# A change to a kernel

A Trainium2 kernel in raw Bass. Each change is traced through the code before it is run; then its result is given, and at the end why.

## The inputs

From the reference program:

~~~python
D_MODEL = 1024
BATCH = 1
SEQ = 1024
DEPTH = 1
DEC_BATCH = 8
DEC_SEQ = 16
PAST_LEN = 512
CHUNK = 64
Q_BLOCK = 128
MIX_DIM = D_MODEL
SSD_WIDTH = MIX_DIM // 2
SSD_HEADDIM = 64
SSD_HEADS = SSD_WIDTH // SSD_HEADDIM
SSD_GROUPS = 2
SSD_HPG = SSD_HEADS // SSD_GROUPS
SSD_STATE = 128
SSD_CONV = 4
SSD_CHUNK = CHUNK
SSD_CONV_DIM = SSD_WIDTH + 2 * SSD_GROUPS * SSD_STATE
DA_WIDTH = MIX_DIM - SSD_WIDTH
DA_DK = 64
DA_DV = 2 * DA_DK
DA_HEADS = DA_WIDTH // DA_DV
REL_BUCKETS = 32
REL_MAX_DIST = 128
D_FF = ((8 * D_MODEL // 3 + 127) // 128) * 128
FFN_CONV = 3
EPS = 1e-6
IN_DIM = SSD_WIDTH + SSD_CONV_DIM + SSD_HEADS + 3 * DA_WIDTH
SPLITS = [SSD_WIDTH,
          SSD_WIDTH + SSD_CONV_DIM,
          SSD_WIDTH + SSD_CONV_DIM + SSD_HEADS,
          SSD_WIDTH + SSD_CONV_DIM + SSD_HEADS + DA_WIDTH,
          SSD_WIDTH + SSD_CONV_DIM + SSD_HEADS + 2 * DA_WIDTH]
kernel_name = 'hybrid_ssd_diffattn_streaming_encoder_step'
~~~

The reference program's inputs, by name, type and shape:

~~~text
x_prompt: float32 [1, 1024, 1024]
x_sample: float32 [8, 16, 1024]
c_prompt: float32 [1, 1024]
c_sample: float32 [8, 1024]
cache_k: float32 [1, 8, 512, 4, 128]
cache_v: float32 [1, 8, 512, 4, 128]
state_ssm: float32 [1, 8, 8, 64, 128]
state_ssm_conv: float32 [1, 8, 3, 1024]
state_ffn_conv: float32 [1, 8, 2, 5632]
w_ada: float32 [1, 1024, 6144]
b_ada: float32 [1, 6144]
norm_mix_w: float32 [1, 1024]
w_in: float32 [1, 1024, 3080]
ssm_conv_w: float32 [1, 4, 1024]
ssm_conv_b: float32 [1, 1024]
ssm_dt_bias: float32 [1, 8]
ssm_a_log: float32 [1, 8]
ssm_d: float32 [1, 8]
ssm_norm_w: float32 [1, 512]
lambda_q1: float32 [1, 64]
lambda_k1: float32 [1, 64]
lambda_q2: float32 [1, 64]
lambda_k2: float32 [1, 64]
attn_subln_w: float32 [1, 128]
rel_bias: float32 [32, 4]
w_out: float32 [1, 1024, 1024]
norm_ffn_w: float32 [1, 1024]
w_up: float32 [1, 1024, 5632]
ffn_conv_w: float32 [1, 3, 5632]
ffn_conv_b: float32 [1, 5632]
w_down: float32 [1, 2816, 1024]
final_norm_w: float32 [1024]
~~~

## The kernel

This version passes the check below. Parts that the changes do not touch are left out, as marked.

~~~python
from contextlib import ExitStack
import numpy as np
import concourse.bass as bass
from concourse import mybir
F32 = mybir.dt.float32
F32R = mybir.dt.float32r
ALU = mybir.AluOpType
ACT = mybir.ActivationFunctionType
AX = mybir.AxisListType
P = 128
D = 1024
KT = D // P
SEQ, NB, TS, PAST = 1024, 8, 16, 512
T = SEQ + NB * TS
NT = T // P
NPT = SEQ // P
# ... lines 17 to 20 left out
NCOND = 1 + NB
# ... lines 22 to 25 left out
TG = 384
NG = T // TG
XB_W = 3 + SEQ + NB * (TS + 3)
def constants():
# ... lines 30 to 57 left out
    at, cols = 0, {}
    for k, v in c.items():
        cols[k] = (at, at + v.shape[1])
        at += v.shape[1]
    return np.concatenate([np.asarray(v, np.float32) for v in c.values()], 1), cols, onehot[0:32].astype(np.float32)
def build(nc, a, o):
# ... lines 64 to 69 left out
    gates_d = dram("gates_scratch", (2, NCOND, D))
    bias_d = dram("bias_scratch", (NH, 384))
    x2_d = dram("x2_scratch", (T, D))
# ... lines 73 to 95 left out
    WR = keep("weights_raw", [P, 3, D])
    WH = [keep(f"weights_hi{i}", [P, D], F32R) for i in range(3)]
    WL = [keep(f"weights_lo{i}", [P, D], F32R) for i in range(3)]
    xr_off = cursor[0]
    XR = keep("x_rows", [P, 2, D])
# ... lines 101 to 128 left out
    CROW = r("cond_rows", [NCOND, D])
    CROWS = r("cond_silu", [NCOND, D])
    VROW = r("vector_rows", [21, P])
    BROW = r("b_ada_rows", [48, P])
    SROW = r("ssm_conv_rows", [29, D])
# ... lines 134 to 144 left out
    ZT = at("z_T", [P, 4, T], R3)
    r = Region(R3, R4)
    UA = [r(f"w_ada_unit{i}", [P, D]) for i in range(4)]
    MRL = r("mod_rows_late", [P, 512])
    GR = at("gate_rows", [NCOND, 2, D], xr_off)
    r = Region(R4, top)
    XRAW = r("conv_in", [P, 2, XB_W])
# ... lines 152 to 157 left out
    XSQ = at("x_squares_unread", [P, 3, D], R4)
    TAILR = at("ssm_tail_rows", [27, D], xr_off)
# ... lines 160 to 190 left out
    PR = r("probs", [P, 2, 2, D])
    attn_off = r.off
    ATT = r("attn", [P, 2, D])
# ... lines 194 to 197 left out
    ATB = [r("attn_T_a", [P, D])]
    IDR = r("ident_r", [P, P], F32R)
    BIASP = at("bias_prompt", [P, NH, 256], R1)
    ATB.append(at("attn_T_b", [P, D], xr_off))
    KTS = at("k_cache_T", [P, 2, NH, 512], R1)
    r = Region(attn_off, attn_off + 8192)
    PSS = [r(f"probs_s{i}", [P, 528]) for i in range(2)]
    CSEL = r("combine", [P, 2, 64])
    ATS = r("attn_T_s", [P, 5, NH, 32])
    OB = r("o_rows_s", [P, P])
    r = Region(xr_off, xr_off + 8192)
    PX = r("probs_new", [P, NB, P])
    r = Region(xr_off + 4096, xr_off + 8192)
    QBD = r("q_blocks", [P, NH, NB, 32])
    YH = at("y_hi", [P, KT, T], R2, F32R)
    YL = at("y_lo", [P, KT, T], R1, F32R)
    r = Region(R4, top)
# ... lines 215 to 224 stand in the diff
    FH = r("h2_hi", [P, KT, NA], F32R)
    FL = r("h2_lo", [P, KT, NA], F32R)
    GT = r("g_T", [P, FT, NA])
    FFNC = r("ffn_conv_cols", [P, 2 * FT, 20])
    FTAIL = r("ffn_conv_tails", [P, 2 * FT, 2 + 2 * NB])
    GH = [r(f"g_hi{i}", [P, TG], F32R) for i in range(2)]
    GL = [r(f"g_lo{i}", [P, TG], F32R) for i in range(2)]
    ff = r.off
    UV = r("up_val", [P, 2, NA + 2])
    UG = r("up_gate", [P, 2, NA + 2])
    CV = r("val", [P, 2, NA])
    CG = r("gate", [P, NA])
    CGS = r("gate_silu", [P, NA])
    SQJ = at("squares_unread", [P, D], ff - 4 * TG * 4)
    YSQR = XR[:, 0, :]
# ... lines 240 to 246 left out
    YA = r("y_new", [P, 3, D])
    r = Region((top - 16384) // 32 * 32, top)
    N2 = r("x2_normed", [P, 2, D])
    N2R = [r("h2_raw", [P, 2, KT, P])]
    r = Region(KEEP_END, KEEP_END + 2 * KT * NA * 4)
    FNW = r("final_norm_rows", [P, D])
    FGS = r("gate_ffn_sample", [P, D])
# ... lines 254 to 257 left out
    FG = r("gate_ffn", [P, D])
    YT_ = r("y_tmp2", [P, 2, 512])
    FROWS = at("ffn_tail_rows", [18, 2 * DFF], h2b)
    ctx = ExitStack()
    with ctx:
        PS = ctx.enter_context(nc.psum_tensor("PS", [P, 8, 512], F32))
        sems = {}
        def sem(name):
            if name not in sems:
                sems[name] = ctx.enter_context(nc.semaphore(name))
            return sems[name]
# ... lines 269 to 273 left out
        def mark(ins, name):
            count[name] = count.get(name, 0) + 1
            ins.then_inc(sem(name), 1)
# ... lines 277 to 351 left out
        x_all = [a["x_prompt"][0, j * P:(j + 1) * P, :] for j in range(NPT)] + \
# ... lines 353 to 366 left out
        def _(sp):
# ... lines 368 to 389 left out
            setup(HB[:, 0, :], a["ssm_dt_bias"].to_broadcast([P, HS]))
            setup(HB[:, 1, :], a["ssm_a_log"].to_broadcast([P, HS]))
            setup(HB[:, 2, :], a["ssm_d"].to_broadcast([P, HS]))
            for i, n in enumerate(("lambda_q1", "lambda_k1", "lambda_q2", "lambda_k2")):
                setup(LQK[:, i, :], a[n].to_broadcast([P, DK]))
            ada_in(2)
            ada_in(3)
            def pair_in(i):
                sp.wait_ge(sem("ada_used"), 4 + max(0, i - 1))
                c0 = LATE_SECTIONS[i // 4] * D
                for t in range(2):
                    k = 2 * (i % 4) + t
                    sp.dma_start(UA[2 * (i % 2) + t][:, :], a["w_ada"][0, k * P:(k + 1) * P, c0:c0 + D])\
# ... lines 403 to 417 left out
        def _(pe):
# ... lines 419 to 567 left out
            def ssd_in(j):
                cols = slice(j * P, (j + 1) * P)
# ... lines 570 to 579 left out
                for k in range(4):
                    turn(PS[:, 0, k * P:(k + 1) * P], XBC[:, k, cols])
                for k in range(4):
                    turn(PS[:, 1, k * P:(k + 1) * P], ZT[:, k, cols])
                for g in range(2):
                    turn(PS[:, 2, g * P:(g + 1) * P], XBC[:, 4 + g, cols])
                for g in range(2):
                    pe.matmul(PS[:, 2, (2 + g) * P:(3 + g) * P], XBC[:, 4 + g, cols], XBC[:, 6 + g, cols],
                              start=True, stop=True)
                for h in range(HS):
                    mm = pe.matmul(PS[:, 3 + h // 4, (h % 4) * P:(h % 4 + 1) * P],
                                   DTA[:, j, h:h + 1].to_broadcast([P, P]), C("upto_p" if j < NPT else "upto_s"),
                                   start=True, stop=True)
                mm.then_inc(sem("ssd_in"), 1)
            def ssd_out(j):
                cols = slice(j * P, (j + 1) * P)
# ... lines 596 to 602 left out
                if 1 <= j < NPT:
                    for g in range(2):
                        mm = pe.matmul(PS[:, 6, g * 256:(g + 1) * 256], XBC[:, 6 + g, cols],
# ... lines 606 to 671 left out
            def yn_turn(j):
# ... lines 673 to 675 left out
                for k in range(4):
                    mm = turn(PS[:, 3 + 4 * (j % 2), k * P:(k + 1) * P], ZT[:, k, j * P:(j + 1) * P])
# ... lines 678 to 793 left out
            def o_sum(i):
# ... lines 795 to 798 left out
                for q in range(4):
                    h, j = divmod(4 * i + q, NT)
                    row = h * NPT + TILE_ORDER.index(j) if j < NPT else NH * NPT
                    mm = pe.matmul(PS[:, 6 + i % 2, q * P:(q + 1) * P], EL[:, row:row + 1].to_broadcast([P, P]), ident,
                                   start=False, stop=q == 3)
                mm.then_inc(sem("o_sum"), 1)
            for g in range(3):
                for f in range(KT):
# ... lines 807 to 811 left out
                    if f < 4:
                        pe.wait_ge(*((sem("yz_lo"), 1) if g == 0 else (sem("yz_lo_late"), g)))
                    else:
                        pe.wait_ge(sem("yo_lo"), ((f - 4) * T + (g + 1) * TG - 1) // 512 + 1)
                    for jj in range(3):
                        for half in range(2):
                            if f == 0 and g >= 1:
                                pe.wait_ge(sem("mix_out"), 6 * (g - 1) + 2 * jj + half + 1)
                            lhs = slice((3 * g + jj) * P, (3 * g + jj + 1) * P)
                            ws = slice(half * 512, (half + 1) * 512)
                            out = PS[:, 2 * jj + half, :]
                            pe.matmul(out, YH[:, f, lhs], WH[n % 3][:, ws], start=(f == 0), stop=False)
                            pe.matmul(out, YH[:, f, lhs], WL[n % 3][:, ws], start=False, stop=False)
                            mm = pe.matmul(out, YL[:, f, lhs], WH[n % 3][:, ws], start=False, stop=(f == KT - 1))
# ... lines 826 to 838 left out
            pe.wait_ge(sem("mix_out"), 18)
# ... lines 840 to 856 left out
            def turn_late(jj):
# ... lines 858 to 862 left out
                for half in range(2):
                    for k in range(4):
                        src = XR[:, jj % 2, (4 * half + k) * P:(4 * half + k + 1) * P]
                        mm = turn(PS[:, 6 + half, k * P:(k + 1) * P], src)
                    mm.then_inc(sem("h_turned"), 1)
            for s, (kind, grp, i) in enumerate(MIXED):
# ... lines 869 to 877 left out
                gg, f = divmod(i, FT)
                gg += 2 * grp
# ... lines 880 to 882 left out
                for jj in range(3):
                    for half in range(2):
                        if f == 0 and gg >= 1:
                            pe.wait_ge(sem("down_out"), 6 * (gg - 1) + 2 * jj + half + 1)
                        lhs = slice(jj * P, (jj + 1) * P)
                        ws = slice(half * 512, (half + 1) * 512)
# ... lines 889 to 909 left out
        def _(ve):
# ... lines 911 to 925 left out
            def setup_cols():
# ... lines 927 to 929 left out
                ch(ve.tensor_reduce(LAM[:, 0:1], LQK[:, 0, :], AX.X, ALU.add))
                ch(ve.tensor_reduce(LAM[:, 1:2], LQK[:, 2, :], AX.X, ALU.add))
# ... lines 932 to 937 left out
            def ada_out(c):
                ve.wait_ge(sem("ada_summed"), c + 1)
                k0 = 4 * (c % 2)
                out(ve.tensor_tensor(SCOL[:, c // 2, k0:k0 + 4, :],
                                     PS[:, 6 + c % 2, 0:4 * NCOND].rearrange("p (k c) -> p k c", k=4),
                                     BCOL[:, 4 * c:4 * c + 4].unsqueeze(2).to_broadcast([P, 4, NCOND]), ALU.add),
# ... lines 944 to 958 left out
            def scale_cols(dst, sec, v0):
                ch(ve.scalar_tensor_tensor(out=dst[:, :, :], in0=SCOL[:, sec, :, :], scalar=1.0,
                                           in1=VCOL[:, v0:v0 + 8].unsqueeze(2).to_broadcast([P, KT, NCOND]),
# ... lines 962 to 964 left out
            def norm_tiles(n0, tiles, A, sh, nbuf, raw, banks, part=None):
                def raw_tile(jj):
                    for half in range(2):
# ... lines 968 to 982 left out
                        else:
                            for k in range(4):
                                d3 = dst[:, k, :].rearrange("p (b t) -> p b t", b=NB)
                                s3 = src[:, k * P:(k + 1) * P].rearrange("p (b t) -> p b t", b=NB)
                                sc = A[:, k0 + k, 1:NCOND].unsqueeze(2).to_broadcast([P, NB, TS])
                                shf = SCOL[:, sh, k0 + k, 1:NCOND].unsqueeze(2).to_broadcast([P, NB, TS])
# ... lines 989 to 994 left out
                for jj in range(first, end):
                    ve.wait_ge(sem("h_sd"), n0 + jj + 1)
                    ch(ve.reciprocal(STAT[:, 16 + jj:17 + jj], STAT[:, jj:jj + 1]))
                    out(ve.tensor_scalar(nbuf[:, jj % 2, :], XR[:, jj % 2, :], STAT[:, 16 + jj:17 + jj], None, ALU.mult),
# ... lines 999 to 1008 left out
            def late_out(s):
# ... lines 1010 to 1014 left out
                else:
                    out(ve.tensor_tensor(SCOL[:, s, :, :], PS[:, 6, 0:KT * NCOND].rearrange("p (k c) -> p k c", k=KT),
                                         BCOL[:, 8 * s + 8:8 * s + 16].unsqueeze(2).to_broadcast([P, KT, NCOND]),
                                         ALU.add), "ada_sum_out")
            for g in range(NG):
                if g == 2:
                    x4 = XIN[:, NPT, :, :].rearrange("p k (b t) -> p k b t", b=NB)
                    ch(ve.tensor_tensor(x4, x4, AM[:, :, 1:NCOND].unsqueeze(3).to_broadcast([P, KT, NB, TS]), ALU.mult))
                    out(ve.tensor_tensor(x4, x4, SCOL[:, 0, :, 1:NCOND].unsqueeze(3).to_broadcast([P, KT, NB, TS]), ALU.add),
# ... lines 1024 to 1030 left out
            out(ve.tensor_tensor(WDTL[:, :, :], WDT[:, :, :], WDTH[:, :, :].bitcast(F32), ALU.subtract), "wdt_split")
            for c in range(8):
                X = XRAW[:, c % 2, :]
                smp = X[:, 3 + SEQ:XB_W].rearrange("p (b t) -> p b t", b=NB)
                if c >= 2:
                    again(ve, "tails")
                mark(ve.memset(X[:, 0:3], 0.0), "dve_step")
# ... lines 1038 to 1043 left out
                for t in range(4):
                    w = SSMC[:, c, t:t + 1]
                    pi, si = X[:, t:t + SEQ], smp[:, :, t:t + TS]
# ... lines 1047 to 1058 left out
                mark(ve.tensor_copy(TAIL[:, c, 0:3], X[:, SEQ:SEQ + 3]), "dve_step")
# ... lines 1060 to 1068 left out
            ch(ve.tensor_tensor(DT[:, :, :], PS[:, 7, 0:NT * HS].rearrange("p (j h) -> p j h", j=NT),
                                HB[:, 0, :].unsqueeze(1).to_broadcast([P, NT, HS]), ALU.add))
# ... lines 1071 to 1076 left out
            ch(ve.scalar_tensor_tensor(out=DTA[:, :, :], in0=DT[:, :, :], scalar=-1.0,
                                       in1=HB[:, 3, :].unsqueeze(1).to_broadcast([P, NT, HS]),
                                       op0=ALU.mult, op1=ALU.mult))
            out(ve.tensor_copy(XD2[0][:, :].rearrange("p (h n) -> p h n", h=HS),
                               DTA[:, NPT, :].unsqueeze(2).to_broadcast([P, HS, HP])), "dve_once")
            ch(ve.tensor_tensor(LAM[:, 2:3], LAM[:, 1:2], LAM[:, 0:1], ALU.subtract))
# ... lines 1083 to 1093 left out
            def ssd_tile_in(j):
# ... lines 1095 to 1099 left out
                for h in range(HS):
                    ins = ve.tensor_scalar(seg[:, h, :], PS[:, 3 + h // 4, (h % 4) * P:(h % 4 + 1) * P],
                                           SM[:, j * 16 + h:j * 16 + h + 1], 0.0, ALU.subtract, ALU.min)
                    mark(ins, "dve_step" if h < HS - 1 else "seg")
                xs = heads(PS[:, 0, :])
                mark(ve.tensor_tensor(heads(XD[:, :]), xs, DT[:, j, :].unsqueeze(2).to_broadcast([P, HS, HP]), ALU.mult),
                     "xd")
                mark(ve.tensor_tensor(heads(YX[:, :]), xs, HB[:, 2, :].unsqueeze(2).to_broadcast([P, HS, HP]), ALU.mult),
# ... lines 1108 to 1111 left out
                for g in range(2):
                    ins = ve.tensor_tensor(s4[:, g, :, :], s4[:, g, :, :],
                                           CBM[:, g, :].unsqueeze(1).to_broadcast([P, 4, P]), ALU.mult)
                    mark(ins, "dve_step" if g == 0 else "ssd_m")
                again(ve, "ssd_read")
            def ssd_tile_out(j):
# ... lines 1118 to 1120 left out
                if j >= 1:
                    mark(ve.tensor_tensor(heads(Y2[:, :]), heads(PS[:, 6, :]),
                                          ESM[:, j * 16:j * 16 + 8].unsqueeze(2).to_broadcast([P, HS, HP]), ALU.mult),
                         "dve_step")
                if 1 <= j < NPT:
                    ve.wait_ge(sem("cd_exp"), j + 1)
                    mark(ve.tensor_tensor(heads(HT[:, :]), heads(HT[:, :]),
                                          CD[:, j % 2, :].unsqueeze(2).to_broadcast([P, HS, HP]), ALU.mult), "dve_step")
# ... lines 1129 to 1138 left out
                out(ve.tensor_tensor(ZT[:, :, j * P:(j + 1) * P], YX[:, :].rearrange("p (k n) -> p k n", k=4),
                                     ZT[:, :, j * P:(j + 1) * P], ALU.mult), "ssd_y")
# ... lines 1141 to 1154 left out
            for pr in range(4):
                if pr % 2 == 0:
                    if pr:
                        ve.wait_ge(sem("h_add"), pr)
                    out(ve.tensor_tensor(SEG[:, 1, :, :], BC2[0][:, pr // 2, :].unsqueeze(1).to_broadcast([P, NB, P]),
                                         C("inblk").unsqueeze(2).to_broadcast([P, NB, P]), ALU.mult), "b_blocks")
                h0 = H0[pr].rearrange("p (b n) -> p b n", b=NB)
                mark(ve.tensor_tensor(h0, h0, ESM[:, 144 + pr * NB:144 + (pr + 1) * NB].unsqueeze(2)
                                      .to_broadcast([P, NB, P]), ALU.mult), "dve_step")
# ... lines 1164 to 1175 left out
            def y_rows(j):
                for g in range(2):
                    y = ZT[:, 2 * g:2 * g + 2, j * P:(j + 1) * P]
                    mark(ve.tensor_scalar(y, y, SSY[:, 2 * j + g:2 * j + g + 1], None, ALU.mult),
                         "dve_step" if g == 0 else "yn")
            def y_cols(j):
                ve.wait_ge(sem("yn_turned"), j + 1)
                mark(ve.tensor_tensor(ZT[:, :, j * P:(j + 1) * P], PS[:, 3 + 4 * (j % 2), :].rearrange("p (k n) -> p k n", k=4),
                                      VCOL[:, 16:20].unsqueeze(2).to_broadcast([P, 4, P]), ALU.mult), "y_cols")
# ... lines 1185 to 1211 left out
            ch(ve.tensor_tensor(BIASP[:, :, P:2 * P], BIASP[:, :, P:2 * P],
                                C("future").unsqueeze(1).to_broadcast([P, NH, P]), ALU.add))
            ch(ve.tensor_copy(BH[:, :, :], BIASP[:, :, :]))
            out(ve.tensor_tensor(BL[:, :, :], BIASP[:, :, :], BH[:, :, :].bitcast(F32), ALU.subtract), "dve_once")
# ... lines 1216 to 1229 left out
            for s in range(NBK + 1):
                if s < NBK:
                    h, i = blocks[s]
                    W = (i + 1) * P
                    for m in range(2):
# ... lines 1235 to 1238 left out
                        mark(ve.tensor_reduce(MX[:, 2 * (s % 2) + m:2 * (s % 2) + m + 1], PSF[:, c0:c0 + W], AX.X,
# ... lines 1240 to 1274 left out
            keys_out(0)
            for b in range(NB):
                ve.wait_ge(sem("scores_s"), b + 1)
                s0 = (2 + 2 * (b % 2)) * 512
                S = PSF[:, s0:s0 + PAST + TS]
                ch(ve.tensor_tensor(S[:, PAST - P:], S[:, PAST - P:], BIASS[:, :], ALU.add))
                if b >= 2:
                    ve.wait_ge(sem("exp_s"), b - 1)
                out(ve.tensor_reduce(MX[:, b % 2:b % 2 + 1], S, AX.X, ALU.max, negate=True), "row_max_s")
                if b + 1 < NB:
                    keys_out(b + 1)
                weights(b)
                if b >= 1:
                    o_rows(b - 1)
# ... lines 1289 to 1297 stand in the diff
                mark(ve.tensor_tensor(SQ[:, i % 4, :], o_c, o_c, ALU.mult), "o_sq")
            YLF = YL[:, :, :].rearrange("p k t -> p (k t)")
            YHF = YH[:, :, :].rearrange("p k t -> p (k t)")
            def o_normed(i):
                if i < 4:
                    ve.wait_ge(sem("o_sum"), NT)
                else:
                    ve.wait_ge(sem("yo_lo"), i - 3)
                mark(ve.scalar_tensor_tensor(out=SQ[:, i % 4, :], in0=OTF[:, i * 512:(i + 1) * 512],
                                             scalar=VCOL[:, 20:21], in1=RST[:, i, :],
                                             op0=ALU.mult, op1=ALU.mult), "yo_raw")
            def o_low(i):
                ve.wait_ge(sem("yo_hi"), i + 1)
                c0 = 4 * T + i * 512
                mark(ve.tensor_tensor(YLF[:, c0:c0 + 512], SQ[:, i % 4, :], YHF[:, c0:c0 + 512].bitcast(F32),
                                      ALU.subtract), "yo_lo")
            ve.wait_ge(*once("o_rstd"))
            for i in range(NT + 2):
                if i < NT:
                    o_normed(i)
                if i >= 2:
                    o_low(i - 2)
# ... lines 1320 to 1326 stand in the diff
                    if b >= 2:
                        again(ve, added)
                    mark(ve.tensor_tensor(tmp[:, b % 2, :], PS[:, b, :], gates[b // 2][:, (b % 2) * 512:(b % 2 + 1) * 512],
                                          ALU.mult), read)
                    if b >= 1:
                        add(b - 1)
                add(5)
                again(ve, added)
            ve.wait_ge(sem("gm_in"), 32)
            for g in range(3):
                def mix_done(b):
                    if b < 5:
                        ve.wait_ge(sem("out_bank"), 5 * g + b + 1)
                    else:
                        ve.wait_ge(sem("out_used"), (g + 1) * KT)
# ... lines 1342 to 1348 stand in the diff
                        ch(ve.tensor_copy(FFNC[:, half * FT:(half + 1) * FT, :],
                                          PS[:, 6 + half, 0:FT * 20].rearrange("p (c n) -> p c n", c=FT)))
            norm_tiles(0, list(range(6)), AF, 2, N2, N2R[0], BANKS_2, 1)
            def late_normed(jj):
                ve.wait_ge(sem("h_sd"), 6 + jj + 1)
                ch(ve.reciprocal(STAT[:, 16 + jj:17 + jj], STAT[:, jj:jj + 1]))
                out(ve.tensor_scalar(XR[:, jj % 2, :], XR[:, jj % 2, :], STAT[:, 16 + jj:17 + jj], None, ALU.mult),
                    "normed")
            def parts(grp, buf, shift):
                if grp == 0:
                    return (buf[:, shift:shift + NA],)
                s = buf[:, 2 + 256:2 + 256 + NB * (TS + 2)].rearrange("p (b t) -> p b t", b=NB)
                return buf[:, shift:shift + 256], s[:, :, shift:shift + TS]
            def halo(grp, buf, c):
# ... lines 1363 to 1413 left out
            def late_raw(jj):
                def inc(ins, half):
                    out(ins, "h_raw")
                for half in range(2):
# ... lines 1418 to 1423 left out
                    for k in range(4):
# ... lines 1425 to 1427 left out
                        else:
                            d3 = dst[:, k, :].rearrange("p (b t) -> p b t", b=NB)
                            s3 = src[:, k * P:(k + 1) * P].rearrange("p (b t) -> p b t", b=NB)
                            ch(ve.tensor_tensor(d3, s3, AF[:, k0 + k, 1:NCOND].unsqueeze(2).to_broadcast([P, NB, TS]),
                                                ALU.mult))
                            ins = ve.tensor_tensor(d3, d3, SCOL[:, 2, k0 + k, 1:NCOND].unsqueeze(2)
                                                   .to_broadcast([P, NB, TS]), ALU.add)
                        if k < 3:
                            mark(ins, "dve_step")
                    again(ve, "dve_step")
                    out(ins, "h_raw")
            def down_sum(gg):
                def down_done(b):
                    if b < 5:
                        ve.wait_ge(sem("down_bank"), 5 * gg + b + 1)
# ... lines 1443 to 1449 stand in the diff
                    ve.wait_ge(sem("y_sd"), 3 * gg + jj + 1)
                    ch(ve.reciprocal(STAT[:, 32 + jj:33 + jj], STAT[:, 36 + jj:37 + jj]))
                    out(ve.scalar_tensor_tensor(out=YA[:, jj, :], in0=YA[:, jj, :], scalar=STAT[:, 32 + jj:33 + jj],
                                                in1=FNW[:, :], op0=ALU.mult, op1=ALU.mult), "y_final")
            def w_lo(n):
                if n >= NU or not lo_on_dve(n):
                    return
                ve.wait_ge(sem("w_hi"), n + 1)
                mark(ve.tensor_tensor(WL[n % 3][:, :], WR[:, n % 3, :], WH[n % 3][:, :].bitcast(F32), ALU.subtract),
                     "w_lo_dve")
            late_raw(0)
            late_raw(1)
            late_normed(2)
            late_raw(2)
# ... lines 1464 to 1483 left out
        def _(ac):
# ... lines 1485 to 1489 left out
            def load(dst, src, name):
                dma_count[name] = dma_count.get(name, 0) + 16
                ac.dma_start(dst, src).then_inc(sem(name), 16)
            def of_samples(i):
                return bass.AP(gates_d.tensor, (i * NCOND + 1) * D, [[D, NB], [0, TS], [1, D]])
# ... lines 1495 to 1501 left out
            for j in range(NT):
                load(XIN[:, j, :, :], x_all[j].rearrange("p (k n) -> p k n", k=KT), f"x_in{j // 3}")
            ac.wait_ge(sem("cond_in"), 48)
            out(ac.activation(CROWS[:, :], CROW[:, :], ACT.Silu), "act_once")
            for g in range(3):
# ... lines 1507 to 1511 left out
                mark(ac.activation(STAT[:, 3 * g:3 * g + 3], STAT[:, 48 + 3 * g:51 + 3 * g], ACT.Sqrt, bias=C("eps"),
                                   scale=1.0 / D), "x_sd")
# ... lines 1514 to 1519 left out
            def norm_tiles(n0, tiles, src, nbuf, raw, hi, step_at=None):
                N = len(tiles)
                def fetch(jj):
                    load(XR[:, jj % 2, :], src(tiles[jj]), f"xr_in{jj % 2}")
# ... lines 1524 to 1529 left out
                def tile(jj):
# ... lines 1531 to 1533 left out
                    ch(ac.activation(nbuf[:, jj % 2, :], XR[:, jj % 2, :], ACT.Square, accum_out=STAT[:, 48 + jj:49 + jj]))
                    out(ac.activation(STAT[:, jj:jj + 1], STAT[:, 48 + jj:49 + jj], ACT.Sqrt, bias=C("eps"),
                                      scale=1.0 / D), "h_sd")
# ... lines 1537 to 1551 left out
            for g in range(NG):
                n = 3 if g < 2 else 2
                cols = slice(g * TG, g * TG + n * P)
                for k in range(KT):
                    ac.wait_ge(sem("mod_rows"), KT * g + k + 1)
                    mark(ac.activation(HH[:, k, cols].rearrange("p (j n) -> p j n", j=n), XIN[:, 3 * g:3 * g + n, k, :],
# ... lines 1558 to 1560 left out
            load(GR[:, 0, :], a["b_ada"][:, 2 * D:3 * D].to_broadcast([NCOND, D]), "wdt_in")
            load(GR[:, 1, :], a["b_ada"][:, 5 * D:6 * D].to_broadcast([NCOND, D]), "wdt_in")
            load(WDT[:, :, :], a["w_in"][0, :, 1536:1544].rearrange("(k p) n -> p k n", p=P), "wdt_in")
            def in_rows_out(n, g):
# ... lines 1565 to 1567 left out
                if n >= 8:
                    mark(ac.activation(ZT[:, n - 8, g * TG:(g + 1) * TG], src, ACT.Silu), "proj_out")
# ... lines 1570 to 1602 left out
            def h0_load(pr):
                load(H0[pr].rearrange("p (b n) -> p b n", b=NB), h0_d[pr * P:(pr + 1) * P, :, :], f"h0_in{pr}")
            ac.wait_ge(*once("sums_out"))
            out(ac.activation(ESM[:, :], SM[:, :], ACT.Exp), "act_once")
            def ssd_squares(j):
                ac.wait_ge(sem("ssd_y"), j + 1)
                for g in range(2):
                    ch(ac.activation(YSQ[:, :, :], ZT[:, 2 * g:2 * g + 2, j * P:(j + 1) * P], ACT.Square,
                                     accum_out=SSY[:, 2 * j + g:2 * j + g + 1]))
            for j in range(NT):
# ... lines 1613 to 1623 left out
                mark(ac.activation(ZT[:, :, j * P:(j + 1) * P], PS[:, 1, :].rearrange("p (k n) -> p k n", k=4), ACT.Copy),
# ... lines 1625 to 1634 left out
            for n in range(12, 24):
# ... lines 1636 to 1641 left out
                for g in range(NG):
# ... lines 1643 to 1645 left out
                    cols = slice(g * TG, (g + 1) * TG)
                    if i < 0:
                        ins = ac.activation(QT[:, n - 12, cols], src, ACT.Copy, scale=DK ** -0.5)
                    elif i < 4:
                        ins = ac.activation(KTT[:, i, cols], src, ACT.Copy)
                    else:
                        ins = ac.activation((TMPA if i % 2 == 0 else TMPB)[:, cols], src, ACT.Copy)
                    mark(ins, "proj_out")
            phase_end(ac, "proj_qkv")
            def kc_load(b):
                load(KC[:, b % 2, :, :], a["cache_k"][0, b].rearrange("(k p) h n -> p k (h n)", p=P), f"kc_in{b % 2}")
            def vc_load(b):
                load(VC[b % 2][:, :, :], a["cache_v"][0, b].rearrange("(k p) h n -> p k (h n)", p=P), f"vc_in{b % 2}")
# ... lines 1659 to 1731 left out
                if b >= 1:
                    attn_out(b - 1)
            attn_out(NB - 1)
            ac.wait_ge(sem("attn_s_T"), NB + 1)
            o_out(NB - 1)
            phase_end(ac, "attn_sample")
            YHF = YH[:, :, :].rearrange("p k t -> p (k t)")
            def y_hi(g):
                cols = slice(g * TG, (g + 1) * TG)
                mark(ac.activation(YH[:, 0:4, cols], ZT[:, :, cols], ACT.Copy), "y_hi")
            def o_ln(i):
                ac.wait_ge(sem("o_sum"), i + 1)
                mark(ac.activation(RST[:, i, :], PS[:, 6 + i % 2, :], ACT.Ln, bias=C("eps"), scale=1.0 / DV), "o_ln")
            def o_hi(i):
# ... lines 1746 to 1751 stand in the diff
                for i in range(3 * f, 3 * f + 3):
                    o_ln(i)
                if f >= 1:
                    w_hi(N_OUT0 + f + 2)
                if f < 2:
                    y_hi(f + 1)
            again(ac, "o_ln")
            mark(ac.activation(RST[:, :, :], RST[:, :, :], ACT.Exp, scale=-0.5), "act_once")
            for i in range(NT):
                o_hi(i)
                if i in (1, 5):
                    w_hi(N_OUT0 + 5 + i // 4)
            x2_tile = lambda j: x2_d[j * P:(j + 1) * P, :]
            for g in range(3):
                for f in range(KT):
                    if g or f >= 5:
                        w_hi(N_OUT0 + g * KT + f + 2)
                    if (g, f) == (0, 4):
                        ac.wait_ge(sem("yo_lo"), NT)
# ... lines 1771 to 1786 stand in the diff
                                ac.wait_ge(sem(f"rows_out{jj}"), 16)
                            ac.wait_ge(*once("ffn_turned"))
                        norm_tiles(0, list(range(6)), x2_tile, N2, N2R[0], FH[0], step_at=(1, 2, 4, 7).index(f))
            def last_norm(gg, tiles):
                for jj in range(3):
                    j = tiles[3 * gg + jj]
                    ac.wait_ge(sem("y_sum"), 2 * (j + 1))
                    ch(ac.activation(YSQR, YA[:, jj, :], ACT.Square, accum_out=STAT[:, 44 + jj:45 + jj]))
                    out(ac.activation(STAT[:, 36 + jj:37 + jj], STAT[:, 44 + jj:45 + jj], ACT.Sqrt, bias=C("eps"),
                                      scale=1.0 / D), "y_sd")
            for part in range(4, 8):
                norm_tiles(0, list(range(6)), x2_tile, N2, N2R[0], FH[0], step_at=part)
            for jj in range(3):
                ac.wait_ge(sem(f"rows_out{jj}"), 48)
            def late_fetch(jj):
                load(XR[:, jj % 2, :], x2_tile(6 + jj), f"xr_in{jj % 2}")
            def late_stats(jj):
                ac.wait_ge(sem(f"xr_in{jj % 2}"), dma_count[f"xr_in{jj % 2}"])
                junk = SQJ[:, :] if jj < 2 else YT_[:, :, :].rearrange("p a n -> p (a n)")
                ch(ac.activation(junk, XR[:, jj % 2, :], ACT.Square, accum_out=STAT[:, 48 + jj:49 + jj]))
                out(ac.activation(STAT[:, jj:jj + 1], STAT[:, 48 + jj:49 + jj], ACT.Sqrt, bias=C("eps"),
                                  scale=1.0 / D), "h_sd")
            def late_split(jj):
                ac.wait_ge(sem("h_raw"), 2 * (6 + jj + 1))
                mark(ac.activation(FH[1][:, :, jj * P:(jj + 1) * P], N2R[1][:, jj % 2, :, :], ACT.Copy), "h_hi")
            def g_hi(grp, i):
                d = DN0[grp] + i
                if d >= 2:
                    ac.wait_ge(sem("down_used"), d - 1)
                gg, f = divmod(i, FT)
                ac.wait_ge(sem("gated"), FT * grp + f + 1)
                mark(ac.activation(GH[i % 2][:, :], GT[:, f, gg * TG:(gg + 1) * TG], ACT.Copy), "g_hi")
# ... lines 1819 to 1847 left out
            for s, (kind, grp, i) in enumerate(MIXED):
# ... lines 1849 to 1880 left out
                if (kind, grp) == ("d", 0):
                    if i == 1:
                        ac.wait_ge(sem("h_turned"), 2 * (6 + 1))
                        late_fetch(2)
                    if i in SPLIT_AT:
                        late_split(SPLIT_AT.index(i))
                    if i == 2:
                        late_stats(2)
                    if i == SPLIT_AT[2]:
                        load(FG[:, :], gates_d[1, 0:1, :].to_broadcast([P, D]), "fg_in")
                        load(FNW[:, :], a["final_norm_w"].rearrange("(o d) -> o d", o=1).to_broadcast([P, D]), "fg_in")
                        load(FGS[:, :], of_samples(1), "fg_in")
                        for jj in range(3):
                            load(YA[:, jj, :], x2_tile(jj), f"rows_in{jj}")
                    if i in (FT, 2 * FT - 1):
                        last_norm((i - FT) // (FT - 1), range(6))
                    if i == FT + 12:
                        for jj in range(3):
                            ac.wait_ge(sem(f"rows_out{jj}"), 16 * (3 + 1))
                            load(YA[:, jj, :], x2_tile(3 + jj), f"rows_in{jj}")
                if s == MIXED.index(("u", 1, 2 * FT - 1)) + 2:
                    silu(1, FT - 1)
                if (kind, grp, i) == ("d", 1, 8):
                    for jj in range(3):
                        ac.wait_ge(sem(f"rows_out{jj}"), 16 * (3 + 2))
                        load(YA[:, jj, :], x2_tile(6 + jj), f"rows_in{jj}")
            last_norm(2, range(9))
            phase_end(ac, "ffn")
        @block.gpsimd
        def _(gp):
            def w_lo(n):
                if n >= NU:
                    return
                if lo_on_dve(n):
                    return
                gp.wait_ge(sem("w_hi"), n + 1)
                mark(gp.tensor_tensor(WL[n % 3][:, :], WR[:, n % 3, :], WH[n % 3][:, :].bitcast(F32), ALU.subtract), "w_lo")
            def store(dst, src, name):
                gp.dma_start(dst, src).then_inc(sem(name), 16)
            gp.wait_ge(*once("bias_vec"))
            store(bias_d[:, :], BVEC[:, :], "bias_out")
            gp.wait_ge(sem("bias_out"), 16)
# ... lines 1923 to 1925 left out
            def norm_tile(n0, jj, raw, hi, lo):
                gp.wait_ge(sem("h_hi"), n0 + jj + 1)
                c0 = jj * P
                mark(gp.tensor_tensor(lo[:, :, c0:c0 + P], raw[:, jj % 2, :, :],
                                      hi[:, :, c0:c0 + P].bitcast(F32), ALU.subtract), "h_lo")
            for g in range(NG):
                n = 3 if g < 2 else 2
                cols = slice(g * TG, g * TG + n * P)
                for k in range(KT):
                    gp.wait_ge(sem("mod_hi"), KT * g + k + 1)
                    mark(gp.tensor_tensor(HL[:, k, cols].rearrange("p (j n) -> p j n", j=n), XIN[:, 3 * g:3 * g + n, k, :],
                                          HH[:, k, cols].bitcast(F32).rearrange("p (j n) -> p j n", j=n), ALU.subtract),
                         "mod_lo")
            gp.wait_ge(sem("mod_hi"), 3 * KT + 1)
            mark(gp.tensor_tensor(HL[:, :, SEQ:T], XIN[:, NPT, :, :], HH[:, :, SEQ:T].bitcast(F32), ALU.subtract), "mod_lo")
            for n in range(12):
                w_lo(n + 2)
                if n in (1, 3):
                    gp.wait_ge(sem("ada_sum_out"), 4 + n // 2 + 1)
                    store(gates_d[n // 2], GR[:, n // 2, :], "gates_out")
            gp.wait_ge(*once("tail_rows"))
            store(o["ssm_conv_prompt"][0, 0], TAILR[0:3, :], "tails_stored")
            store(o["ssm_conv_sample"][0].rearrange("b t c -> (b t) c"), TAILR[3:27, :], "tails_stored")
            gp.wait_ge(sem("tails_stored"), 32)
            def store_state():
                gp.wait_ge(*once("state_rows"))
                store(o["ssm_prompt"][0, 0].rearrange("(q h) p n -> (h p) q n", q=4),
                      Y2[:, :].rearrange("p (q n) -> p q n", q=4), "state_stored")
            for j in range(NT):
                mask = C("upto_p" if j < NPT else "upto_s").unsqueeze(1).to_broadcast([P, 2, P])
# ... lines 1956 to 1962 left out
                mark(gp.tensor_tensor(XDE2[j % 2][:, :].rearrange("p (h n) -> p h n", h=HS),
                                      XD2[j % 2][:, :].rearrange("p (h n) -> p h n", h=HS),
                                      ESM[:, j * 16 + 8:j * 16 + 16].unsqueeze(2).to_broadcast([P, HS, HP]), ALU.mult),
# ... lines 1966 to 1969 left out
            for pr in range(4):
                gp.wait_ge(sem("h_new"), pr + 1)
                store(hs_d[pr * P:(pr + 1) * P, :, :], H0[pr].rearrange("p (b n) -> p b n", b=NB), "h_stored")
# ... lines 1973 to 1975 left out
            store(BREV3[:, :, :], bass.AP(bias_d.tensor, 0, [[1, P], [384, 3], [1, 256]]), "bias_in")
            store(BREV1[:, :], bass.AP(bias_d.tensor, 3 * 384, [[1, P], [1, 256]]), "bias_in")
            for h in range(NH):
                for m in range(2):
                    r0 = 32 * h + TS * m
                    store(BREVS[r0:r0 + TS, :], bass.AP(bias_d.tensor, h * 384 + 112, [[1, TS], [1, 144]]), "bias_in")
            kp_d = o["k_prompt"][0, 0].rearrange("(j p) h n -> p j h n", p=P)
            ks_d = o["k_sample"][0].rearrange("b t h n -> (b t) h n")
            for n in range(12, 24):
                w_lo(n + 2)
                h = n - 18
                if 0 <= h < NH:
                    gp.wait_ge(sem("kv_rows"), h + 1)
                    rows = (TMPA if h % 2 == 0 else TMPB)[:, :].rearrange("p (j n) -> p j n", j=NT)
                    store(kp_d[:, :, h, :], rows[:, 0:NPT, :], f"k_stored{h % 2}")
                    store(ks_d[:, h, :], rows[:, NPT, :], f"k_stored{h % 2}")
            gp.wait_ge(sem("k_stored0"), 64)
            gp.wait_ge(sem("k_stored1"), 64)
            phase_end(gp, "proj_qkv")
            store(o["v_prompt"][0, 0].rearrange("(j p) h n -> p j (h n)", p=P), VTOK[:, 0:NPT, :], "v_stored")
            store(o["v_sample"][0].rearrange("b t h n -> (b t) (h n)"), VTOK[:, NPT, :], "v_stored")
            gp.wait_ge(sem("v_stored"), 32)
            phase_end(gp, "attn_prompt")
            phase_end(gp, "attn_sample")
            def x2_store(g):
# ... lines 2001 to 2013 stand in the diff
                        x2_store(g - 1)
            x2_store(2)
            for jj in range(6):
                norm_tile(0, jj, N2R[0], FH[0], FL[0])
            y_rows = [o["y_prompt"][0, j * P:(j + 1) * P, :] for j in range(NPT)] + \
                     [o["y_sample"].rearrange("b t d -> (b t) d")]
            def y_store(gg):
                for jj in range(3):
                    j = 3 * gg + jj
                    gp.wait_ge(sem("y_final"), j + 1)
                    store(y_rows[j], YA[:, jj, :], f"rows_out{jj}")
            def g_lo(grp, i):
                gp.wait_ge(sem("g_hi"), DN0[grp] + i + 1)
                gg, f = divmod(i, FT)
                mark(gp.tensor_tensor(GL[i % 2][:, :], GT[:, f, gg * TG:(gg + 1) * TG],
                                      GH[i % 2][:, :].bitcast(F32), ALU.subtract), "g_lo")
# ... lines 2030 to 2034 left out
                if (kind, grp) == ("d", 0) and 1 <= i < 2 * FT - 1:
                    g_lo(0, i + 1)
                if (kind, grp, i) == ("d", 0, 2 * FT - 1):
                    g_lo(1, 0)
                if (kind, grp) == ("d", 1) and i + 1 < FT:
                    g_lo(1, i + 1)
                w_lo(N_MIXED + s + 2)
                if (kind, grp) == ("d", 0) and i in SPLIT_AT:
                    norm_tile(6, SPLIT_AT.index(i), N2R[1], FH[1], FL[1])
                if (kind, grp, i) == ("d", 0, FT + 4):
                    y_store(0)
                if (kind, grp, i) == ("d", 1, 3):
                    y_store(1)
            gp.wait_ge(sem("ftail_out"), FT // 2)
            store(o["ffn_conv_prompt"][0, 0], FROWS[0:2, :], "ftail_stored")
            store(o["ffn_conv_sample"][0].rearrange("b t c -> (b t) c"), FROWS[2:18, :], "ftail_stored")
            y_store(2)
            for jj in range(3):
                gp.wait_ge(sem(f"rows_out{jj}"), 16 * (3 + 3))
            gp.wait_ge(sem("ftail_stored"), 32)
            phase_end(gp, "ffn")
_INS = ['x_prompt', 'x_sample', 'c_prompt', 'c_sample', 'cache_k', 'cache_v', 'state_ssm', 'state_ssm_conv',
        'state_ffn_conv', 'w_ada', 'b_ada', 'norm_mix_w', 'w_in', 'ssm_conv_w', 'ssm_conv_b', 'ssm_dt_bias',
        'ssm_a_log', 'ssm_d', 'ssm_norm_w', 'lambda_q1', 'lambda_k1', 'lambda_q2', 'lambda_k2', 'attn_subln_w',
        'rel_bias', 'w_out', 'norm_ffn_w', 'w_up', 'ffn_conv_w', 'ffn_conv_b', 'w_down', 'final_norm_w']
_OUTS = [('y_prompt', (1, 1024, 1024)), ('y_sample', (8, 16, 1024)), ('k_prompt', (1, 1, 1024, 4, 128)),
         ('v_prompt', (1, 1, 1024, 4, 128)), ('ssm_prompt', (1, 1, 8, 64, 128)), ('ssm_conv_prompt', (1, 1, 3, 1024)),
         ('ffn_conv_prompt', (1, 1, 2, 5632)), ('k_sample', (1, 8, 16, 4, 128)), ('v_sample', (1, 8, 16, 4, 128)),
         ('ssm_sample', (1, 8, 8, 64, 128)), ('ssm_conv_sample', (1, 8, 3, 1024)), ('ffn_conv_sample', (1, 8, 2, 5632))]
def kernel(**inputs):
    import numpy as _np
    import concourse.bacc as _bacc
    from concourse import mybir as _mybir
    from concourse.bass_utils import run_bass_kernel_spmd as _run
    nc = _bacc.Bacc("TRN2", target_bir_lowering=False, num_devices=1)
    arrays, ins, outs = {}, {}, {}
# ... lines 2071 to 2079 left out
~~~

## The check

Each version is built for the chip and then run in the instruction-level simulator with its race detector on. The run must end, and the outputs must be finite and agree with the reference within bounds. A version can fail by a data race, a semaphore race, a deadlock, NaN or inf, wrong values, a read of memory that it has not written, or a refusal by the build. The simulator fills memory that was never written with NaN and refuses most reads of bytes that still belong to an earlier tile. The race detector takes semaphore waits and drains, with what follows from them, as order. Queue order serves between TensorE's matmuls and transposes, except in the row-tile case below; on another engine it does not order a compute instruction's write after an earlier compute instruction's read, whatever the distance. It also counts as data races, when nothing orders them, two engines on one PSUM bank and 32-partition quadrant, reads included; two matmuls from different row tiles of one tiling mode into one bank and quadrant; and two Pool instructions in which different Q7 cores both read or both write the same 16 partitions, the cores being counted from each operand's start partition. A wait on an engine's compute instruction covers its earlier compute instructions. Most reads of SBUF or PSUM bytes last written under another tensor's name are refused, padding included.

## Change 1, to the kernel above

~~~diff
--- before.py
+++ after.py
@@ -215,10 +215,12 @@
     SQ = r("o_squares", [P, 4, 512])
     RST = r("o_rstd", [P, NT, 512])
     r = Region(R1 + KT * T * 4, R2)
+    X0C = r("x_new_first", [P, D])
+    XT_ = r("x_tmp", [P, 2, 512])
     GMP = r("gate_prompt", [P, D])
+    XA = r("x_new", [P, 3, D])
     GMS = r("gate_sample", [P, D])
-    XT_ = r("x_tmp", [P, 2, 512])
-    XA = r("x_new", [P, 3, D])
+    XM = [[XR[:, 0, :], XR[:, 1, :], X0C[:, :]]] + [[XA[:, jj, :] for jj in range(3)]] * 2
     FROW = at("ffn_conv_rows", [20, 2 * DFF], R4)
     r = Region(KEEP_END, top)
     NA = 768
@@ -1289,9 +1291,11 @@
             o_rows(NB - 1)
             phase_end(ve, "attn_sample")
             OTF = OT[:, :, :].rearrange("p h t -> p (h t)")
-            ve.wait_ge(sem("y_hi"), 1)
-            mark(ve.tensor_tensor(YL[:, 0:4, 0:TG], ZT[:, :, 0:TG], YH[:, 0:4, 0:TG].bitcast(F32), ALU.subtract), "yz_lo")
             for i in range(NT):
+                if i == 3:
+                    ve.wait_ge(sem("y_hi"), 1)
+                    mark(ve.tensor_tensor(YL[:, 0:4, 0:TG], ZT[:, :, 0:TG], YH[:, 0:4, 0:TG].bitcast(F32), ALU.subtract),
+                         "yz_lo")
                 if i >= 4:
                     ve.wait_ge(sem("o_sum"), i - 3)
                 o_c = OTF[:, i * 512:(i + 1) * 512]
@@ -1320,7 +1324,7 @@
             def gate_and_add(bank_done, gates, X, tmp, read, added):
                 def add(b):
                     ve.wait_ge(sem(read), count[read] - (1 if b < 5 else 0))
-                    x = X[:, b // 2, (b % 2) * 512:(b % 2 + 1) * 512]
+                    x = X[b // 2][:, (b % 2) * 512:(b % 2 + 1) * 512]
                     mark(ve.tensor_tensor(x, x, tmp[:, b % 2, :], ALU.add), added)
                 for b in range(6):
                     bank_done(b)
@@ -1342,7 +1346,7 @@
                     ve.wait_ge(sem(f"rows_in{b // 2}"), 16 * (g + 1))
                 if g == 2:
                     norm_tiles(0, list(range(6)), AF, 2, N2, N2R[0], BANKS_2, 0)
-                gate_and_add(mix_done, [GMS if 3 * g + jj == NPT else GMP for jj in range(3)], XA, XT_, "mix_out", "x_new")
+                gate_and_add(mix_done, [GMS if 3 * g + jj == NPT else GMP for jj in range(3)], XM[g], XT_, "mix_out", "x_new")
                 if g == 1:
                     ve.wait_ge(*once("ffn_turned"))
                     for half in range(2):
@@ -1443,7 +1447,8 @@
                     else:
                         ve.wait_ge(sem("down_used"), (gg + 1) * FT)
                     ve.wait_ge(sem(f"rows_in{b // 2}"), 16 * (3 + gg + 1))
-                gate_and_add(down_done, [FGS if 3 * gg + jj == NPT else FG for jj in range(3)], YA, YT_,
+                gate_and_add(down_done, [FGS if 3 * gg + jj == NPT else FG for jj in range(3)],
+                             [YA[:, jj, :] for jj in range(3)], YT_,
                              "down_out", "y_sum")
             def y_final(gg):
                 for jj in range(3):
@@ -1746,6 +1751,9 @@
                 ac.wait_ge(sem("yo_raw"), i + 1)
                 c0 = 4 * T + i * 512
                 mark(ac.activation(YHF[:, c0:c0 + 512], SQ[:, i % 4, :], ACT.Copy), "yo_hi")
+            for jj in range(3):
+                load(XM[0][jj], x_all[jj], f"rows_in{jj}")
+            load(GMP[:, :], gates_d[0, 0:1, :].to_broadcast([P, D]), "gm_in")
             y_hi(0)
             w_hi(N_OUT0 + 2)
             for f in range(3):
@@ -1771,16 +1779,15 @@
                         load(FROW[0:3, :], a["ffn_conv_w"][0], "ffn_rows")
                         load(FROW[3:4, :], a["ffn_conv_b"], "ffn_rows")
                         load(FROW[4:20, :], a["state_ffn_conv"][0].rearrange("b t c -> (b t) c"), "ffn_rows")
-                    if (g, f) == (0, 5):
-                        load(GMP[:, :], gates_d[0, 0:1, :].to_broadcast([P, D]), "gm_in")
+                    if (g, f) == (0, 4):
                         load(GMS[:, :], of_samples(0), "gm_in")
-                    if (g, f) == (0, 4):
+                    if (g, f) in ((0, 5), (2, 4)):
                         for jj in range(3):
-                            load(XA[:, jj, :], x_all[jj], f"rows_in{jj}")
-                    if g >= 1 and f == 4:
-                        for jj in range(3):
-                            ac.wait_ge(sem(f"rows_out{jj}"), 16 * g)
-                            load(XA[:, jj, :], x_all[3 * g + jj], f"rows_in{jj}")
+                            if g == 0:
+                                ac.wait_ge(sem(f"rows_in{jj}"), 16)
+                            else:
+                                ac.wait_ge(sem(f"rows_out{jj}"), 32)
+                            load(XA[:, jj, :], x_all[3 * (1 + g // 2) + jj], f"rows_in{jj}")
                     if g == 2 and f in (1, 2, 4, 7):
                         if f == 1:
                             for jj in range(3):
@@ -2001,13 +2008,14 @@
                 for jj in range(3):
                     gp.wait_ge(sem("x_new"), 6 * g + 2 * jj + 2)
                     j = 3 * g + jj
-                    store(x2_d[j * P:(j + 1) * P, :], XA[:, jj, :], f"rows_out{jj}")
+                    store(x2_d[j * P:(j + 1) * P, :], XM[g][jj], f"rows_out{jj}")
             for g in range(3):
                 for f in range(KT):
                     w_lo(N_OUT0 + g * KT + f + 2)
-                    if g == 0 and f < 2:
-                        cols = slice((f + 1) * TG, (f + 2) * TG)
-                        gp.wait_ge(sem("y_hi"), f + 2)
+                    if g == 0 and f in (3, 5):
+                        y = f // 2
+                        cols = slice(y * TG, (y + 1) * TG)
+                        gp.wait_ge(sem("y_hi"), y + 1)
                         mark(gp.tensor_tensor(YL[:, 0:4, cols], ZT[:, :, cols], YH[:, 0:4, cols].bitcast(F32), ALU.subtract),
                              "yz_lo_late")
                     if g >= 1 and f == 1:
~~~

### Trace

1. Hunks in order.
 - Region: adds `X0C` (4096 B), moves `XT_`, `GMP`, `GMS`, and defines `XM`, whose group 0 is `XR[:, 0, :]`, `XR[:, 1, :]`, `X0C` and whose groups 1 and 2 are `XA`.
 - Vector: the `yz_lo` subtraction moves to `i == 3` of the squares loop.
 - `gate_and_add`: indexes a list. The mix call passes `XM[g]`; the down call passes `YA` slices.
 - Scalar, before `y_hi(0)`: loads `XM[0][jj]` (`rows_in0..2`) and `GMP` (`gm_in`).
 - Scalar, output loop: `GMS` at (0,4); `XA` at (0,5) after `rows_in` 16; `XA` at (2,4) after `rows_out` 32. The wait `rows_out{jj} >= 16*g` at (1,4) disappears.
 - Pool: stores come from `XM[g][jj]`; the late `YL` subtractions move to f = 3 and 5.

2. Layout. Offsets from `R1 + KT*T*4` were `GMP` 0, `GMS` 4096, `XT_` 8192, `XA` 12288 to 24576. They become `X0C` 0, `XT_` 4096, `GMP` 8192, `XA` 12288 to 24576, `GMS` 24576 to 28672. `XA` stays in place, and the sum grows by 4096 B. The values of R1 and R2 are left out, so the fit cannot be formed.

3. Do the early loads land on live bytes? They follow `phase_end(ac, "attn_sample")`, and the `probs_new`, `q_blocks` and `attn_T_b` users of the `xr_off` bytes belong to the attention phases. The body of `phase_end` is left out. For `X0C` and `GMP` the old loads came after `ac.wait_ge(sem("yo_lo"), NT)`. The new ones come before it, so a buffer such as `OT` at those bytes would matter. `OT`'s place is left out, so nothing is concluded. `XA` and `GMS` still come after that wait, since (0,4) begins with it.

4. `gate_and_add`. For b = 0..5, `X[b // 2]` takes entries 0, 0, 1, 1, 2, 2, each `[P, 1024]`, cut into 512 columns. `XM` has three groups. `YA` gives three slices. Shapes and operands stay legal, all SBUF fp32 beside `tmp`.

5. `yz_lo`. Trips i = 0, 1, 2 write `SQ` slots 0 to 2; at i = 3 the Vector engine waits for `y_hi >= 1`. Scalar issues `y_hi(0)` before any `o_ln`, and only DMA issues and `GMP` come in front of it. So no cycle: `y_hi(0)` needs nothing from those squares. The matmuls for f < 4 of g = 0 still wait on `yz_lo` 1.

6. Pool's late halves. At f = 3, y = 1, columns 384 to 768, wait `y_hi` 2; at f = 5, y = 2, columns 768 to 1152, wait `y_hi` 3. `yz_lo_late` reaches 2, matching the matmul waits for g = 1 and 2. In front of them stand `w_lo(N_OUT0 + 5)` and `w_lo(N_OUT0 + 7)`. Their `w_hi` calls are at Scalar's `i in (1, 5)` trips and at (0,5), none of which needs a late half. No hang shows here.

7. `rows_in{jj}`. Early load: 16. At (0,5) Scalar waits 16, then loads tiles 3 to 5: 32. At (2,4) it loads tile `3 * (1 + 1) + jj` = 6 to 8: 48. The Vector waits are `16 * (g + 1)` = 16, 32, 48. Each next increment is issued only after the previous sixteen were awaited (the (2,4) load lies behind `rows_out` 32, which lies behind the Vector additions). `YA` then continues at 64. `gm_in` totals 32 and the Vector engine waits 32. These counts close.

8. `XA` reuse. The (0,5) load writes `XA` first; group 1 adds in place; the store of group 1 reads it; the (2,4) load waits for `rows_out{jj}` 32. Two stores can total 32 only when both are complete, so that wait is sound.

9. Which other wait on `rows_out` stands? At g = 2, f = 1 the old code has `for jj in range(3): ac.wait_ge(sem(f"rows_out{jj}"), 16)`, followed by `ffn_turned` and `norm_tiles(..., step_at=0)`. The `fetch` there is `load(XR[:, jj % 2, :], src(tiles[jj]), ...)`, reading `x2_d` and overwriting `XR`. The threshold 16 is meant to say that store 0 has landed. Can store 1's increments meet it too?

10. Old order: store 0 adds 16; Scalar at (1,4) waits 16 and only then loads `XA` for group 1; the Vector engine waits for `rows_in` 32; `x_new` reaches 8; Pool issues store 1. Store 1 was therefore always after store 0's sixteen, and the 16 at (2,1) had one meaning.

11. New order: store 0 is issued by Pool at (1,1) after `x_new` 2, 4, 6. Group 1's `XA` load waits only for `rows_in` 16, at (0,5). The Vector additions of group 1 wait for banks, `rows_in` 32 and their own semaphores; none names `rows_out`. Pool reaches (2,1), waits `x_new` 8 and calls `store(x2_d[3*P...], XM[1][0], "rows_out0")`. `store` is a bare `gp.dma_start(...).then_inc(sem(name), 16)`. No wait on store 0 remains on this path.

12. Does Scalar's own (2,1) wait hold store 1 back? At (2,1) Pool first runs `w_lo(N_OUT0 + 19)`, which needs the matching `w_hi`. Scalar calls `w_hi(N_OUT0 + 2*8 + 1 + 2)` at the head of (2,1), before the `rows_out` waits. So Pool may pass while Scalar still stands at 16. `x_new` 8 to 12 comes from the Vector engine's group 1, whose matmuls belong to weights already split. Nothing printed makes store 1 wait for that Scalar wait.

13. Does the shared Pool queue order them? The Trainium skill's DMA page says DMAs through the same engine are not ordered in completion, and that two DMAs in flight on one semaphore can let a threshold pass on the later one's partial increments. So `rows_out0 >= 16` can be met by, say, 12 of store 0 plus 4 of store 1. The scenario is narrow in time, since a whole mix group lies between the stores, yet no semaphore forbids it.

14. Consequence. The fetch after that wait writes `XR` under name `XR`, which store 0 now reads (`XM[0][0]`, `XM[0][1]`), and reads the rows of `x2_d` that store 0 writes. Both depend on the ambiguous wait. The semaphore fault is the root, and a data race would be its shadow.

15. Weighing. Counts, shapes and queue order hold elsewhere; the space and the early `X0C`/`GMP` bytes rest on unseen lines. The removed wait at (1,4) leaves the 16-wait at (2,1) open to increments of two stores in flight. The forecast is a semaphore race on `rows_out`, with a data race on `XR` or `x2_d` as the lesser alternative.

Verdict before the run: it fails with a semaphore race (chance of passing: 24 in 100).

### Result

The version failed with a semaphore race.

~~~text
SemaphoreRace: Pool (I-16565) increments semaphore 237:rows_out0 from 16 to 32 and is not ordered after Activation (I-14909)'s wait for it >= 16, which can be met by Pool (I-16543) (incremented it to 16) and also by this update: on hardware the wait may pass after either.
~~~

## Trying a fix

Steps 9 to 13 found it: Activation I-14909 is the (2,1) wait for `rows_out0` >= 16, I-16543 store 0 and I-16565 store 1, which lifts 16 to 32. Store 1 must follow store 0's sixteen, for every `jj`; a Pool wait supplies that without delaying the `XA` loads.

~~~diff
--- before.py
+++ after.py
@@ -2009,4 +2009,6 @@
                     gp.wait_ge(sem("x_new"), 6 * g + 2 * jj + 2)
                     j = 3 * g + jj
+                    if g >= 1:
+                        gp.wait_ge(sem(f"rows_out{jj}"), 16 * g)
                     store(x2_d[j * P:(j + 1) * P, :], XM[g][jj], f"rows_out{jj}")
             for g in range(3):
~~~

Store 1 now follows all sixteen increments that Scalar's wait counted, so the threshold has one meaning on all three semaphores. Store 2 waits for 32 likewise. No count changes, and the awaited stores were issued a whole group earlier, so no cycle arises. The `rows_in` counts are already chained. The remaining risk is a hidden data race on the early `XR`, `X0C` or `GMP` loads, whose earlier users are partly left out. Chance of passing: 85 in 100.

The patched version passed the check.

The run confirms that ordering store 1 after store 0's sixteen closes the race and that the check finds nothing behind it; the patched version was not run on a chip. The patch cures the fault but gives up the overlap of the two stores. "without delaying the `XA` loads" holds at (0,5) only: the (2,4) load waits for store 1. Store 2's wait is redundant, since its `rows_in` 48 load follows Scalar's `rows_out` 32.

## Why change 1 failed

The rule, from the race detector: a later increment that can also meet a wait must be ordered after that wait, or after the increments that the wait counted. Before the change, the wait at (1,4) protected these lines, because group 1's additions could begin only once its load had come through that wait.

A chip is exposed too, by the partial increments of step 13. How likely that is here was not measured.

The trace in hindsight. Steps 10 to 13 decided it, and they hold: the lost chain through (1,4), then the bare `store`, then partial increments.

Steps 2 and 3 left the space and the early `X0C` and `GMP` loads open on unseen lines. The patched version leaves both alone and passed, so the check accepts them; that settles nothing about a chip. Step 14's fetch at `step_at=0` rests on the left-out body of `norm_tiles`. Its lesser data race hangs on the same ambiguous wait, whose threshold the patched version makes unambiguous.

To carry over. When a change drops a wait on a store's semaphore, as here where the later round loads into another buffer, check every remaining wait on that semaphore. Each later increment that could also meet such a wait must still come after that wait or after the increments that it counted. If neither order is left, one way to restore it is to make the issuer of the next store wait for the earlier one.
